# A change to a kernel

A Trainium2 kernel in Tile. Each change is traced through the code before it is run; then its result is given, and at the end why.

## The inputs

From the reference program:

~~~python
D_MODEL = 1024
BATCH = 1
SEQ = 1024
DEPTH = 1
DEC_BATCH = 8
DEC_SEQ = 8
PAST_LEN = 8192
PAGE_SIZE = 128
MIX_WIDTH = D_MODEL
A_GROUPS = 4
A_WIDTH = MIX_WIDTH // 2
A_CH = A_WIDTH // A_GROUPS
CHUNK = 128
R_HEADS = 4
R_WIDTH = MIX_WIDTH - A_WIDTH
R_DK = R_WIDTH // R_HEADS
R_DV = R_WIDTH // R_HEADS
RET_CHUNK = 128
ROPE_BASE = 10000.0
IN_WIDTH = 2 * A_WIDTH + 4 * R_WIDTH
N_MEM = 256
CA_HEADS = 4
CA_DH = D_MODEL // CA_HEADS
PEER_HEADS = 8
PEER_KEYS = 128
PEER_EXPERTS = PEER_KEYS * PEER_KEYS
PEER_TOPK = 16
PEER_DKEY = 256
PEER_DHALF = PEER_DKEY // 2
PEER_BLOCK = 128
ALPHA = (2 * DEPTH) ** 0.25
BETA = (8 * DEPTH) ** -0.25
LN_EPS = 1e-5
kernel_name = 'hybrid_gmlp_retention_peer_step'
_first_inputs = setup_inputs
_narrow_inputs = setup_inputs
~~~

The reference program's inputs, by name, type and shape:

~~~text
x_prompt: float32 [1, 1024, 1024]
x_sample: float32 [8, 8, 1024]
mem_prompt: float32 [1, 256, 1024]
cache_mem_k: float32 [1, 8, 256, 4, 256]
cache_mem_v: float32 [1, 8, 256, 4, 256]
state_ret: float32 [1, 8, 4, 128, 128]
w_in: float32 [1, 1024, 3072]
w_s: float32 [1, 4, 128, 128]
b_s: float32 [1, 4, 128]
gate_ln_g: float32 [1, 4, 128]
gate_ln_b: float32 [1, 4, 128]
ret_gn_g: float32 [1, 4, 128]
ret_gn_b: float32 [1, 4, 128]
w_o: float32 [1, 1024, 1024]
ln1_g: float32 [1, 1024]
ln1_b: float32 [1, 1024]
ca_wq: float32 [1, 1024, 1024]
ca_wk: float32 [1, 1024, 1024]
ca_wv: float32 [1, 1024, 1024]
ca_wo: float32 [1, 1024, 1024]
ln2_g: float32 [1, 1024]
ln2_b: float32 [1, 1024]
peer_wq: float32 [1, 1024, 2048]
peer_subkeys: float32 [1, 8, 2, 128, 128]
peer_u: float32 [1, 16384, 1024]
peer_v: float32 [1, 16384, 1024]
ln3_g: float32 [1, 1024]
ln3_b: float32 [1, 1024]
~~~

## The kernel

This version passes the check below.

~~~python
from contextlib import ExitStack
import numpy as np
import concourse.bass as bass
import concourse.tile as tile
from concourse import mybir
from concourse._compat import with_exitstack
F32 = mybir.dt.float32
F32R = mybir.dt.float32r
I32 = mybir.dt.int32
U32 = mybir.dt.uint32
AF = mybir.ActivationFunctionType
ALU = mybir.AluOpType
AX = mybir.AxisListType
D = 1024
NT = 8
SMP = 8
KB = 8
QK = 2
ALPHA = 2.0 ** 0.25
EPS = 1e-5
GAM = [1.0 - 2.0 ** (-5.0 - h) for h in range(4)]
BATCHES = [[0], [1, 2], [3, 8], [4, 5], [6, 7]]
NWB = 5
NG = 6
LAG = 3
NFL = 5
GT = [0, 1, 2, 3, 8]
DT = [4, 5, 6, 7]
FB = 2
COST_G = 2.2
NEG = -3.0e38
def rows(t):
    return 64 if t == SMP else 128
C_OFF = {}
def _consts():
    f = np.float32
    i = np.arange(128, dtype=np.float64)
    cols = []
    off = [0]
    def put(name, a):
        a = np.asarray(a, np.float64).astype(f)
        full = np.zeros((128, int(np.prod(a.shape[1:]))), f)
        full[: a.shape[0]] = a.reshape(a.shape[0], -1)
        C_OFF[name] = (off[0], full.shape[1])
        off[0] += full.shape[1]
        cols.append(full)
    put("ident", np.eye(128))
    inv = (f(1.0) / (f(10000.0) ** (np.arange(64, dtype=f) / f(64)))).astype(f)
    pos = np.zeros((9, 128), f)
    for t in range(8):
        pos[t] = np.arange(128) + 128 * t
    pos[8] = 8192 + np.arange(128) % 8
    ang = (pos[:, :, None] * inv[None, None, :]).astype(f)
    global ROT
    ROT = np.ascontiguousarray(np.stack([np.cos(ang), np.sin(ang)], 2).reshape(9, 128, 128).astype(f))
    g = np.array(GAM)
    s = i[:64] % 8
    bb = i[:64] // 8
    put("qd", np.stack([g[None] ** (i[:, None] + 1), np.pad(g[None] ** (s[:, None] + 1), ((0, 64), (0, 0)))], 1))
    put("kd", np.stack([g[None] ** (127 - i[:, None]), np.pad(g[None] ** (7 - s[:, None]), ((0, 64), (0, 0)))], 1))
    m = (i[None, :] >= i[:, None])[:, None, :] * g[None, :, None] ** (-(i[:, None, None] + 1))
    put("mask", m)
    ms = ((s[None, :] >= s[:, None]) & (bb[None, :] == bb[:, None]))[:, None, :] * g[None, :, None] ** (-(s[:, None, None] + 1))
    put("mask_s", ms)
    put("tri", (i[None, :] >= i[:, None]) * 1.0)
    put("tri_s", ((s[None, :] >= s[:, None]) & (bb[None, :] == bb[:, None])) * 1.0)
    put("bm", (bb[:, None] == np.arange(8)[None]) * 1.0)
    put("iota", np.tile(np.arange(128.0)[None], (128, 1)))
    put("i16", np.tile(np.arange(16.0)[None], (128, 1)))
    return np.concatenate(cols, 1)
CONST = _consts()
class Weights:
    def __init__(self, nc, pool, seq, src):
        self.nc, self.pool, self.seq, self.src = nc, pool, seq, src
        self.tiles = {}
        self.loaded = 0
        self.done = 0
        self.load()
    def load(self):
        while self.loaded < len(self.seq) and self.loaded < self.done + NWB:
            name, c, q = self.seq[self.loaded]
            w = self.pool.tile([128, QK, 512], F32, name="w", tag="w", bufs=NWB)
            self.nc.sync.dma_start(w, self.src[name][c, q])
            self.tiles[self.loaded] = w
            self.loaded += 1
    def mm(self, i, p, lT, last):
        for k in range(KB):
            u = (KB // QK) * i + k // QK
            self.nc.tensor.matmul(p, lhsT=lT(k), rhs=self.tiles[u][:, k % QK, :], start=k == 0, stop=k == KB - 1)
            if last and k % QK == QK - 1:
                del self.tiles[u]
                self.done += 1
                self.load()
@with_exitstack
def body(ctx: ExitStack, tc: tile.TileContext, a):
    nc = tc.nc
    pg = ctx.enter_context(tc.tile_pool(name="pg", bufs=1))
    pc = ctx.enter_context(tc.tile_pool(name="pc", bufs=1, space=bass.MemoryType.PSUM))
    dr = ctx.enter_context(tc.tile_pool(name="dr", bufs=1, space=bass.MemoryType.DRAM))
    ctx.enter_context(tc.manual_schedule())
    fctx = ExitStack()
    sb = fctx.enter_context(tc.tile_pool(name="sb", bufs=1))
    ps = fctx.enter_context(tc.tile_pool(name="ps", bufs=1, space=bass.MemoryType.PSUM))
    def T(shape, tag, bufs=1, dt=F32):
        return sb.tile(shape, dt, name=tag, tag=tag, bufs=bufs)
    def TG(shape, tag, bufs=1, dt=F32):
        return pg.tile(shape, dt, name=tag, tag=tag, bufs=bufs)
    def MM():
        return ps.tile([128, 512], F32, name="mm", tag="mm", bufs=3)
    def SM():
        return ps.tile([128, 512], F32, name="sm", tag="sm", bufs=3)
    def bc(ap1d, n, P=128):
        return bass.AP(tensor=ap1d.tensor, offset=ap1d.offset, ap=[[0, P], [1, n]])
    cst = TG([128, CONST.shape[1]], "cst")
    nc.scalar.dma_start(cst, a["const"])
    def C(name, P=128):
        o, n = C_OFF[name]
        return cst[:P, o:o + n]
    ident = C("ident")
    i16 = C("i16")
    iota = C("iota")
    gsc = dr.tile([16, 128, 128, 32], F32, name="gsc")
    x2Td = {t: dr.tile([128, 8, 128], F32, name=f"x2T{t}") for t in DT}
    qdv = C("qd").rearrange("p (t h) -> p t h", t=2)
    kdv = C("kd").rearrange("p (t h) -> p t h", t=2)
    maskv = C("mask").rearrange("p (h i) -> p h i", h=4)
    maskv_s = C("mask_s").rearrange("p (h i) -> p h i", h=4)
    seq = []
    plan = []
    for bi, batch in enumerate(BATCHES):
        for name, n in (("w_in", 6), ("wk", 2), ("wv", 2), ("w_o", 2), ("wq", 2), ("wo", 2), ("pq", 4)):
            if name in ("wk", "wv") and bi:
                continue
            for c in range(n):
                plan.append((bi, name, c))
                for q in range(KB // QK):
                    seq.append((name, c, q))
    wsT = T([128, 4, 128], "wsT")
    wsS = T([64, 4, 64], "wsS")
    bsT = T([128, 4], "bsT")
    bsS = T([64, 4], "bsS")
    memkT = T([128, 8, 256], "memkT")
    memv = T([128, 2, 1024], "memv")
    S = T([128, 4, 128], "S")
    gl = T([128, 4, 512], "gl")
    diag = None
    mhalf = TG([128, 1], "mhalf")
    nc.vector.memset(mhalf, -0.5)
    def load_small():
        nc.scalar.dma_start(wsT, a["wsT"])
        nc.scalar.dma_start(wsS, a["wsS"])
        nc.scalar.dma_start(bsT, a["bsT"])
        nc.scalar.dma_start(bsS, a["bsS"])
        for j, n in enumerate(("gate_ln_g", "gate_ln_b", "ret_gn_g", "ret_gn_b")):
            nc.scalar.dma_start(gl[:, j, :], bc(a[n], 512))
        nc.vector.tensor_tensor(wsT, wsT, C("tri").unsqueeze(1).to_broadcast([128, 4, 128]), op=ALU.mult)
        nc.vector.tensor_tensor(wsS, wsS, C("tri_s", 64).unsqueeze(1).to_broadcast([64, 4, 64]), op=ALU.mult)
        nc.vector.memset(S, 0.0)
    done = {}
    st = {}
    def stats(src, P, n, tag):
        b = TG([128, 2, 6], "bn_" + tag, 2)
        w = min(n, 512)
        for j in range(n // w):
            nc.vector.bn_stats(b[:P, j, :], src[:, j * w:(j + 1) * w])
        mv = TG([128, 4], "mv_" + tag, 3)
        nc.vector.bn_aggr(mv[:P, 0:2], b[:P, :n // w, :].rearrange("p a b -> p (a b)"))
        nc.vector.tensor_scalar(mv[:P, 2:3], mv[:P, 1:2], EPS, None, op0=ALU.add)
        nc.gpsimd.tensor_tensor(mv[:P, 2:3], mv[:P, 2:3], mhalf[:P], op=ALU.pow)
        nc.vector.scalar_tensor_tensor(mv[:P, 3:4], mv[:P, 0:1], -1.0, mv[:P, 2:3], op0=ALU.mult, op1=ALU.mult)
        return mv
    def norm(out, src, mv, P):
        nc.scalar.activation(out, src, AF.Identity, bias=mv[:P, 3:4], scale=mv[:P, 2:3])
    def transposes(src, P, n):
        p = SM()
        for j in range(n):
            nc.tensor.transpose(p[:, j * P:(j + 1) * P], src[:P, j * 128:(j + 1) * 128], ident[:P, :P])
        return p
    def post_gate(t, c, p):
        P = rows(t)
        uv = T([128, 512], "g1", 3)
        nc.scalar.activation(uv[:P], p[:P], AF.Gelu_apprx_tanh)
        van = uv[:, 256:512]
        for j in range(2):
            g = 2 * c + j
            mv = stats(uv[:P, 256 + j * 128:384 + j * 128], P, 128, "g")
            norm(van[:P, j * 128:(j + 1) * 128], uv[:P, 256 + j * 128:384 + j * 128], mv, P)
        nc.vector.tensor_mul(van[:P], van[:P], gl[:P, 0, c * 256:(c + 1) * 256])
        nc.vector.tensor_add(van[:P], van[:P], gl[:P, 1, c * 256:(c + 1) * 256])
        if t == SMP:
            nc.scalar.dma_start(a["gv_out"][:, c * 256:(c + 1) * 256], van[:64])
        yield
        m = SM()
        w, b = (wsS, bsS) if t == SMP else (wsT, bsT)
        for j in range(2):
            g = 2 * c + j
            nc.tensor.matmul(m[:P, j * 128:(j + 1) * 128], lhsT=w[:, g, :], rhs=van[:P, j * 128:(j + 1) * 128],
                             start=True, stop=True)
        for j in range(2):
            g = 2 * c + j
            nc.vector.scalar_tensor_tensor(st["cat", t][:P, g * 128:(g + 1) * 128], m[:P, j * 128:(j + 1) * 128],
                                           b[:, g:g + 1], uv[:P, j * 128:(j + 1) * 128], op0=ALU.add, op1=ALU.mult)
        yield
    def post_ret(t, h, p):
        P = rows(t)
        smp = t == SMP
        kind = int(smp)
        r = T([128, 5, 128], "ret", 3)
        q, k, v, sg, kd = (r[:P, j, :] for j in range(5))
        nc.scalar.activation(v, p[:P, 256:384], AF.Copy)
        th = T([128, 128], "th", 2)
        nc.scalar.activation(th[:P], p[:P, 384:512], AF.Tanh, scale=0.5)
        co, si = st["rot", t][:P, 0:64], st["rot", t][:P, 64:128]
        tm = T([128, 2, 2, 64], "rt", 1)
        for j, dst, sc in ((0, q, qdv[:P, kind, h:h + 1]), (1, k, 128.0 ** -0.5)):
            x1 = p[:P, j * 128:j * 128 + 64]
            x2 = p[:P, j * 128 + 64:j * 128 + 128]
            stt = nc.vector.scalar_tensor_tensor
            stt(tm[:P, j, 0, :], x2, sc, si, op0=ALU.mult, op1=ALU.mult)
            stt(tm[:P, j, 1, :], x1, sc, si, op0=ALU.mult, op1=ALU.mult)
            stt(dst[:, 0:64], x1, sc, co, op0=ALU.mult, op1=ALU.mult)
            stt(dst[:, 64:128], x2, sc, co, op0=ALU.mult, op1=ALU.mult)
            nc.vector.tensor_sub(dst[:, 0:64], dst[:, 0:64], tm[:P, j, 0, :])
            nc.vector.tensor_add(dst[:, 64:128], dst[:, 64:128], tm[:P, j, 1, :])
        nc.vector.scalar_tensor_tensor(sg, th[:P], 1.0, p[:P, 384:512], op0=ALU.add, op1=ALU.mult)
        nc.scalar.activation(kd, k, AF.Copy, scale=kdv[:P, kind, h:h + 1])
        yield
        tp = SM()
        nc.tensor.transpose(tp[:, 0:P], q, ident[:P, :P])
        nc.tensor.transpose(tp[:, 128:128 + P], k, ident[:P, :P])
        qk = T([128, 2, 128], "g2", 3)
        nc.scalar.activation(qk[:, :, :P], tp[:, :256].rearrange("p (a b) -> p a b", a=2)[:, :, :P], AF.Copy)
        if smp:
            big = T([128, 4096], "big")
            S8, vm, sn = (big[:, j * 1024:(j + 1) * 1024].rearrange("p (b e) -> p b e", b=8) for j in range(3))
            dg = big[:, 3072:3648]
            nc.vector.memset(dg, 0.0)
            nc.sync.dma_start(S8, a["state"].rearrange("(b h) p e -> h p b e", h=4)[h])
            nc.vector.tensor_copy(dg.rearrange("p (b x) -> p b x", x=72)[:, :, 0:8],
                                  tp[:, :64].rearrange("p (b x) -> p b x", x=8))
            nc.vector.tensor_tensor(vm[:64], v.unsqueeze(1).to_broadcast([64, 8, 128]),
                                    C("bm", 64).unsqueeze(2).to_broadcast([64, 8, 128]), op=ALU.mult)
        yield
        ip = SM()
        nc.tensor.matmul(ip[:P, :P], lhsT=qk[:, 1, :P], rhs=qk[:, 0, :P], start=True, stop=True)
        im = T([128, 128], "im", 2)
        nc.vector.tensor_mul(im[:P, :P], ip[:P, :P], (maskv_s if smp else maskv)[:P, h, :])
        yield
        op = SM()
        nc.tensor.matmul(op[:P, :128], lhsT=im[:P, :P], rhs=v, start=True, stop=False)
        if smp:
            for b in range(8):
                nc.tensor.matmul(op[:P, :128], lhsT=dg[:, b * 64:b * 64 + 64], rhs=S8[:, b, :],
                                 start=False, stop=b == 7)
            for j in range(2):
                kv = SM()
                nc.tensor.matmul(kv, lhsT=kd, rhs=vm[:64, 4 * j:4 * j + 4, :].rearrange("p a b -> p (a b)"),
                                 start=True, stop=True)
                nc.vector.scalar_tensor_tensor(sn[:, 4 * j:4 * j + 4, :].rearrange("p a b -> p (a b)"),
                                               S8[:, 4 * j:4 * j + 4, :].rearrange("p a b -> p (a b)"), GAM[h] ** 8, kv,
                                               op0=ALU.mult, op1=ALU.add)
            nc.scalar.dma_start(a["rs_out"].rearrange("(b h) p e -> h p b e", h=4)[h], sn)
        else:
            nc.tensor.matmul(op[:P, :128], lhsT=qk[:, 0, :], rhs=S[:, h, :], start=False, stop=True)
            kv = SM()
            nc.tensor.matmul(kv[:, :128], lhsT=kd, rhs=v, start=True, stop=True)
            nc.vector.scalar_tensor_tensor(S[:, h, :], S[:, h, :], GAM[h] ** 128, kv[:, :128], op0=ALU.mult,
                                           op1=ALU.add)
            if t == NT - 1:
                nc.scalar.dma_start(a["rp_out"][h], S[:, h, :])
        mv = stats(op[:P, :128], P, 128, "r")
        on = T([128, 128], "on", 2)
        norm(on[:P], op[:P, :128], mv, P)
        nc.vector.tensor_mul(on[:P], on[:P], gl[:P, 2, h * 128:(h + 1) * 128])
        nc.vector.tensor_add(on[:P], on[:P], gl[:P, 3, h * 128:(h + 1) * 128])
        nc.vector.scalar_tensor_tensor(st["cat", t][:P, 512 + h * 128:640 + h * 128], sg, 0.5, on[:P], op0=ALU.mult,
                                       op1=ALU.mult)
        yield
    def to_aT(src, t, key):
        P = rows(t)
        aT = T([128, 8, 128], "aT", 3)
        st[key, t] = aT
        for j in range(2):
            p = transposes(src[:, j * 512:(j + 1) * 512], P, 4)
            dst = aT[:, 4 * j:4 * j + 4, :P]
            nc.scalar.activation(dst, p[:, :4 * P].rearrange("p (a b) -> p a b", a=4), AF.Copy)
    def post_cat(t):
        to_aT(st.pop(("cat", t)), t, "catT")
        yield
    def xslice(t):
        return a["xs"] if t == SMP else a["xp"][t * 128:(t + 1) * 128, :]
    def post_res(t, c, p, key, res, which):
        P = rows(t)
        if c == 0:
            if res is None:
                x = T([128, 1024], "nat", 4)
                nc.sync.dma_start(x[:P], xslice(t))
                st["res", t] = x
            else:
                st["res", t] = st.pop((res, t))
            st["pre", t] = T([128, 1024], "nat", 4)
        pre = st["pre", t]
        nc.vector.scalar_tensor_tensor(pre[:P, c * 512:(c + 1) * 512], st["res", t][:P, c * 512:(c + 1) * 512], ALPHA,
                                       p[:P], op0=ALU.mult, op1=ALU.add)
        if c == 0:
            yield
            return
        del st["res", t], st["pre", t]
        mv = stats(pre[:P], P, 1024, "l")
        norm(pre[:P], pre[:P], mv, P)
        g = st["ln", which]
        nc.vector.tensor_mul(pre[:P], pre[:P], g[:P, 0, :])
        nc.vector.tensor_add(pre[:P], pre[:P], g[:P, 1, :])
        if key == "x2":
            x2 = dr.tile([P, 1024], F32, name=f"x2d{t}")
            nc.sync.dma_start(x2, pre[:P])
            done["x2", t] = x2
        else:
            st[key, t] = pre
        yield
        to_aT(pre[:P], t, key + "T")
        if key == "x2" and t in DT:
            nc.sync.dma_start(x2Td[t], st["x2T", t])
        yield
    def load_ln(which):
        g = T([128, 2, 1024], "lng", 1)
        for j, n in enumerate("gb"):
            nc.sync.dma_start(g[:, j, :], bc(a[f"ln{which}_{n}"], 1024))
        st["ln", which] = g
    def softmax(sc, P):
        mx = T([128, 4], "mx", 2)
        nc.vector.tensor_reduce(mx[:P, 0:2], sc[:P].rearrange("p (h m) -> p h m", h=2), axis=AX.X, op=ALU.max,
                                negate=True)
        p = T([128, 512], "g3", 3)
        for j in range(2):
            nc.scalar.activation(p[:P, j * 256:(j + 1) * 256], sc[:P, j * 256:(j + 1) * 256], AF.Exp,
                                 bias=mx[:P, j:j + 1], accum_out=mx[:P, 2 + j:3 + j])
        nc.vector.reciprocal(mx[:P, 2:4], mx[:P, 2:4])
        for j in range(2):
            nc.vector.tensor_scalar(p[:P, j * 256:(j + 1) * 256], p[:P, j * 256:(j + 1) * 256], mx[:P, 2 + j:3 + j], None,
                                    op0=ALU.mult)
        return p
    def post_att(t, c, p):
        P = rows(t)
        qc = T([128, 512], "g1", 3)
        nc.scalar.activation(qc[:P], p[:P], AF.Copy, scale=1.0 / 16.0)
        yield
        tp = transposes(qc[:P], P, 4)
        qT = T([128, 4, 128], "g2", 3)
        nc.scalar.activation(qT, tp.rearrange("p (a b) -> p a b", a=4), AF.Copy)
        yield
        sc = SM()
        for j in range(4):
            nc.tensor.matmul(sc[:, (j // 2) * 256:(j // 2 + 1) * 256], lhsT=qT[:, j, :], rhs=memkT[:, 4 * c + j, :],
                             start=j % 2 == 0, stop=j % 2 == 1)
        pr = softmax(sc, P)
        yield
        tp = transposes(pr[:P], P, 4)
        pT = T([128, 4, 128], "g4", 2)
        nc.scalar.activation(pT, tp.rearrange("p (a b) -> p a b", a=4), AF.Copy)
        if c == 0:
            st["caT", t] = T([128, 8, 128], "aT", 3)
        yield
        cp = SM()
        for d in range(4):
            for mb in range(2):
                nc.tensor.matmul(cp[:, d * 128:(d + 1) * 128],
                                 lhsT=memv[:, mb, c * 512 + d * 128:c * 512 + (d + 1) * 128],
                                 rhs=pT[:, (d // 2) * 2 + mb, :], start=mb == 0, stop=mb == 1)
        nc.scalar.activation(st["caT", t][:, 4 * c:4 * c + 4, :P], cp[:, :4 * P].rearrange("p (a b) -> p a b", a=4),
                             AF.Copy)
        yield
    def post_att_s(c, p):
        t = SMP
        big = T([128, 4096], "big")
        ring = [big[:, j * 512:(j + 1) * 512].rearrange("p (a b) -> p a b", a=2) for j in range(5)]
        dg = big[:, 2560:3712].rearrange("p (d x) -> p d x", d=2)
        nc.vector.memset(dg, 0.0)
        dgv = dg.rearrange("p d (b x) -> p d b x", x=72)[:, :, :, 0:8]
        qc = T([128, 512], "g1", 3)
        nc.scalar.activation(qc[:64], p[:64], AF.Copy, scale=1.0 / 16.0)
        if c == 0:
            st["caT", t] = T([128, 8, 128], "aT", 3)
        tp = transposes(qc[:64], 64, 4)
        qT = T([128, 4, 128], "g2", 3)
        nc.scalar.activation(qT[:, :, :64], tp[:, :256].rearrange("p (a b) -> p a b", a=4), AF.Copy)
        sc = SM()
        for h in range(2):
            nc.vector.tensor_copy(dgv, qT[:, 2 * h:2 * h + 2, :64].rearrange("p d (b x) -> p d b x", x=8))
            for b in range(8):
                kb = ring[(8 * h + b) % 5]
                nc.sync.dma_start(kb, a["ckT"][b, 2 * c + h])
                for j in range(2):
                    nc.tensor.matmul(sc[:64, h * 256:(h + 1) * 256], lhsT=dg[:, j, b * 64:b * 64 + 64], rhs=kb[:, j, :],
                                     start=b == 0 and j == 0, stop=b == 7 and j == 1)
        pr = softmax(sc, 64)
        tp = transposes(pr[:64], 64, 4)
        pT = T([128, 4, 128], "g4", 2)
        nc.scalar.activation(pT[:, :, :64], tp[:, :256].rearrange("p (a b) -> p a b", a=4), AF.Copy)
        cp = SM()
        for h in range(2):
            nc.vector.tensor_copy(dgv, pT[:, 2 * h:2 * h + 2, :64].rearrange("p d (b x) -> p d b x", x=8))
            for b in range(8):
                vb = ring[(16 + 8 * h + b) % 5]
                nc.sync.dma_start(vb, a["cv"][b].rearrange("(mb p) d -> p mb d", p=128)[:, :, c * 512 + h * 256:c * 512 + h * 256 + 256])
                for mb in range(2):
                    nc.tensor.matmul(cp[:64, h * 256:(h + 1) * 256], lhsT=dg[:, mb, b * 64:b * 64 + 64], rhs=vb[:, mb, :],
                                     start=b == 0 and mb == 0, stop=b == 7 and mb == 1)
        ca = T([128, 512], "g1", 3)
        nc.scalar.activation(ca[:64], cp[:64], AF.Copy)
        cp = transposes(ca[:64], 64, 4)
        nc.scalar.activation(st["caT", t][:, 4 * c:4 * c + 4, :64], cp[:, :256].rearrange("p (a b) -> p a b", a=4), AF.Copy)
        yield
    def post_peer(t, c, p, sub):
        P = rows(t)
        dn = t in DT
        if c == 0:
            st["eid", t] = T([128, 2, 128], "eid", 2)
            if dn:
                done["gw", t] = T([128, 128], "gwd", 2)
            else:
                done["gw", t] = TG([128, 128], "gw", NFL)
                done["ix", t] = TG([128, 128], "ix", NFL, I32)
                done["ixT", t] = TG([128, 128], "ixT", NFL, I32)
        q = T([128, 512], "g1", 3)
        nc.scalar.activation(q[:P], p[:P], AF.Copy)
        yield
        tp = transposes(q[:P], P, 4)
        qT = T([128, 4, 128], "g2", 3)
        nc.scalar.activation(qT[:, :, :P], tp[:, :4 * P].rearrange("p (a b) -> p a b", a=4), AF.Copy)
        yield
        sp = SM()
        for j in range(4):
            nc.tensor.matmul(sp[:P, j * 128:(j + 1) * 128], lhsT=qT[:, j, :P], rhs=sub[:, j, :], start=True,
                             stop=True)
        s = T([128, 512], "g3", 3)
        nc.scalar.activation(s[:P], sp[:P], AF.Copy)
        yield
        sv = T([128, 4, 16], "sv", 2)
        si = T([128, 4, 16], "si", 2, U32)
        for j in range(4):
            x = s[:P, j * 128:(j + 1) * 128]
            nc.vector.max(sv[:P, j, 0:8], x)
            nc.vector.max_index(si[:P, j, 0:8], sv[:P, j, 0:8], x)
            nc.vector.match_replace(x, sv[:P, j, 0:8], x, NEG)
            nc.vector.max(sv[:P, j, 8:16], x)
            nc.vector.max_index(si[:P, j, 8:16], sv[:P, j, 8:16], x)
            if j == 1:
                yield
        sif = T([128, 4, 16], "sif", 2)
        nc.vector.tensor_copy(sif[:P], si[:P])
        yield
        cd = T([128, 2, 256], "g4", 2)
        svv = sv[:P].rearrange("p (h c) e -> p h c e", c=2)
        for j in range(2):
            nc.vector.tensor_tensor(cd[:P, j].rearrange("p (x y) -> p x y", x=16),
                                    svv[:, j, 0, :].unsqueeze(2).to_broadcast([P, 16, 16]),
                                    svv[:, j, 1, :].unsqueeze(1).to_broadcast([P, 16, 16]), op=ALU.add)
        fv = T([128, 2, 16], "fv", 2)
        fi = T([128, 2, 16], "fi", 2, U32)
        for j in range(2):
            x = cd[:P, j]
            nc.vector.max(fv[:P, j, 0:8], x)
            nc.vector.max_index(fi[:P, j, 0:8], fv[:P, j, 0:8], x)
            nc.vector.match_replace(x, fv[:P, j, 0:8], x, NEG)
            nc.vector.max(fv[:P, j, 8:16], x)
            nc.vector.max_index(fi[:P, j, 8:16], fv[:P, j, 8:16], x)
        yield
        ab = T([128, 2, 2, 16], "ab", 2, U32)
        nc.vector.tensor_scalar(ab[:P, 0], fi[:P], 4, None, op0=ALU.logical_shift_right)
        nc.vector.tensor_scalar(ab[:P, 1], fi[:P], 15, None, op0=ALU.bitwise_and)
        abf = T([128, 2, 2, 16], "abf", 2)
        nc.vector.tensor_copy(abf[:P], ab[:P])
        ij = T([128, 2, 2, 16], "ij", 2)
        siv = sif[:P].rearrange("p (h c) e -> p c h e", c=2)
        for w in range(2):
            oh = T([128, 2, 16, 16], "oh", 1)
            nc.vector.tensor_tensor(oh[:P].rearrange("p h e x -> p (h e) x"),
                                    abf[:P, w].rearrange("p h e -> p (h e)").unsqueeze(2).to_broadcast([P, 32, 16]),
                                    i16[:P].unsqueeze(1).to_broadcast([P, 32, 16]), op=ALU.is_equal)
            for j in range(2):
                nc.vector.tensor_tensor(oh[:P, j], oh[:P, j], siv[:, w, j, :].unsqueeze(1).to_broadcast([P, 16, 16]),
                                        op=ALU.mult)
            nc.vector.tensor_reduce(ij[:P, w], oh[:P], axis=AX.X, op=ALU.add)
        eid = st["eid", t]
        if dn:
            nc.vector.tensor_copy(eid[:, :, c * 32:(c + 1) * 32].rearrange("p c (h e) -> p c h e", h=2), ij)
        else:
            nc.vector.scalar_tensor_tensor(eid[:P, 0, c * 32:(c + 1) * 32].rearrange("p (h e) -> p h e", h=2), ij[:P, 0],
                                           128.0, ij[:P, 1], op0=ALU.mult, op1=ALU.add)
            nc.vector.tensor_copy(done["ix", t][:P, c * 32:(c + 1) * 32], eid[:P, 0, c * 32:(c + 1) * 32])
        gw = done["gw", t]
        sm = T([128, 4], "smx", 2)
        nc.vector.tensor_scalar(sm[:P, 0:2], fv[:P, :, 0], -1.0, None, op0=ALU.mult)
        for j in range(2):
            nc.scalar.activation(gw[:P, c * 32 + j * 16:c * 32 + j * 16 + 16], fv[:P, j, :], AF.Exp, bias=sm[:P, j:j + 1],
                                 accum_out=sm[:P, 2 + j:3 + j])
        nc.vector.reciprocal(sm[:P, 2:4], sm[:P, 2:4])
        for j in range(2):
            nc.vector.tensor_scalar(gw[:P, c * 32 + j * 16:c * 32 + j * 16 + 16],
                                    gw[:P, c * 32 + j * 16:c * 32 + j * 16 + 16], sm[:P, 2 + j:3 + j], None, op0=ALU.mult)
        done["u", t, c] = True
        yield
        if c == 3 and dn:
            tp = SM()
            for j, src in enumerate((eid[:, 0, :], eid[:, 1, :], gw)):
                nc.tensor.transpose(tp[:, j * 128:(j + 1) * 128], src, ident)
            kt = T([128, 3, 128], "kt", 2)
            nc.scalar.activation(kt, tp[:, :384].rearrange("p (a b) -> p a b", a=3), AF.Copy)
            yield
            n = DT.index(t)
            while st.get("gsl"):
                yield
            st["gsl"] = True
            for q in range(4):
                gs = T([128, 128, 32], "big")
                for tt in range(0, 32, 4):
                    g4 = SM()
                    for r in range(4):
                        tok = q * 32 + tt + r
                        oh = T([128, 2, 128], "ohd", 4)
                        nc.vector.tensor_scalar(oh[:, 0, :], iota, kt[:, 1, tok:tok + 1], None, op0=ALU.is_equal)
                        nc.vector.tensor_scalar(oh[:, 1, :], iota, kt[:, 0, tok:tok + 1], kt[:, 2, tok:tok + 1],
                                                op0=ALU.is_equal, op1=ALU.mult)
                        nc.tensor.matmul(g4[:, r * 128:(r + 1) * 128], lhsT=oh[:, 0, :], rhs=oh[:, 1, :], start=True,
                                         stop=True)
                    nc.scalar.activation(gs[:, :, tt:tt + 4].rearrange("p i t -> p t i"),
                                         g4.rearrange("p (t i) -> p t i", t=4), AF.Copy)
                    if tt % 8 == 4:
                        yield
                nc.sync.dma_start(gsc[4 * n + q], gs)
            st["gsl"] = False
        elif c == 3:
            tp = SM()
            nc.tensor.transpose(tp[:, :P], eid[:P, 0, :], ident[:P, :P])
            nc.vector.tensor_copy(done["ixT", t][:, :P], tp[:, :P])
            done["v", t] = True
        yield
    active = []
    def add(t, g):
        active.append((t, g))
        step_all()
    def step_all():
        for e in list(active):
            try:
                next(e[1])
            except StopIteration:
                active.remove(e)
    def drain(t):
        while any(e[0] == t for e in active):
            step_all()
    def post_mem(which, c, mb, p):
        mk = T([128, 512], "g1", 3)
        nc.scalar.activation(mk, p, AF.Copy)
        nc.scalar.dma_start(a["mk_out" if which == "wk" else "mv_out"][mb * 128:(mb + 1) * 128, c * 512:(c + 1) * 512], mk)
        if which == "wv":
            nc.vector.tensor_copy(memv[:, mb, c * 512:(c + 1) * 512], mk)
            yield
            return
        yield
        tp = transposes(mk, 128, 4)
        nc.vector.tensor_copy(memkT[:, 4 * c:4 * c + 4, mb * 128:(mb + 1) * 128], tp.rearrange("p (a b) -> p a b", a=4))
        yield
    W = Weights(nc, sb, seq, a)
    def front():
        memT = T([128, 2, 8, 128], "big")
        for i, (bi, name, c) in enumerate(plan):
            batch = BATCHES[bi]
            if name == "w_in" and c == 0:
                while fin[0] + NFL < sum(1 for x in GT if x <= batch[-1]):
                    yield None
                for t in batch:
                    P = rows(t)
                    aT = T([128, 8, 128], "aT", 3)
                    nc.sync.dma_start(aT[:, :, :P], a["xsT"] if t == SMP else a["xpT"][t])
                    st["xT", t] = aT
                    st["cat", t] = T([128, 1024], "nat", 4)
                    st["rot", t] = T([128, 128], "rot", 3)
                    nc.scalar.dma_start(st["rot", t], a["rot"][t])
                if bi == 0:
                    load_small()
                    nc.sync.dma_start(memT, a["memT"].rearrange("m p k t -> p m k t"))
            if name == "pq":
                sub = T([128, 4, 128], "sub", 2)
                nc.sync.dma_start(sub, a["subT"][:, 4 * c:4 * c + 4, :])
            if name == "w_o" and c == 0:
                load_ln(1)
            if name == "wo" and c == 0:
                load_ln(2)
            if name in ("wk", "wv"):
                for mb in range(2):
                    p = MM()
                    W.mm(i, p, lambda k: memT[:, mb, k, :], mb == 1)
                    add("m", post_mem(name, c, mb, p))
                    yield 7.5
                continue
            if name == "wq" and c == 0:
                drain("m")
            for t in batch:
                P = rows(t)
                if c == 0:
                    if name == "w_o":
                        drain(t)
                        add(t, post_cat(t))
                    drain(t)
                key = {"w_in": "xT", "w_o": "catT", "wq": "x1T", "wo": "caT", "pq": "x2T"}[name]
                lT = st[key, t]
                p = MM()
                W.mm(i, p[:P], lambda k: lT[:, k, :P], t == batch[-1])
                if c == {"w_in": 5, "w_o": 1, "wq": 1, "wo": 1, "pq": 3}[name]:
                    del st[key, t]
                if name == "w_in":
                    add(t, post_gate(t, c, p) if c < 2 else post_ret(t, c - 2, p))
                elif name == "w_o":
                    add(t, post_res(t, c, p, "x1", None, 1))
                elif name == "wq":
                    add(t, post_att_s(c, p) if t == SMP else post_att(t, c, p))
                elif name == "wo":
                    add(t, post_res(t, c, p, "x2", "x1", 2))
                else:
                    add(t, post_peer(t, c, p, sub))
                yield 9.0
        while active:
            step_all()
            yield 3.0
    fin = [0]
    jobs = []
    for t in GT:
        P = rows(t)
        for k in range(128):
            jobs.append(("u", t, k))
        for r in range(32):
            for c in range(P // 32):
                jobs.append(("v", t, c * 32 + r))
    def finish(y, t, lg, lb):
        P = rows(t)
        mv = stats(y[:P], P, 1024, "y")
        norm(y[:P], y[:P], mv, P)
        nc.vector.tensor_mul(y[:P], y[:P], lg[:P])
        nc.vector.tensor_add(y[:P], y[:P], lb[:P])
        nc.scalar.dma_start(a["ys_out"] if t == SMP else a["yp_out"][t * 128:(t + 1) * 128, :], y[:P])
    def dense():
        ctx2 = ctx.enter_context(ExitStack())
        pd = ctx2.enter_context(tc.tile_pool(name="pd", bufs=1))
        pp = ctx2.enter_context(tc.tile_pool(name="pp", bufs=1, space=bass.MemoryType.PSUM))
        def TD(shape, tag, bufs=1, dt=F32):
            return pd.tile(shape, dt, name=tag, tag=tag, bufs=bufs)
        def split(hi, lo, raw):
            nc.scalar.activation(hi, raw, AF.Copy)
            nc.vector.tensor_tensor(lo, raw, hi.bitcast(F32), op=ALU.subtract)
        nd = len(DT)
        NB = 128
        xh = TD([128, 8, nd * 128], "xh", 1, F32R)
        xl = TD([128, 8, nd * 128], "xl", 1, F32R)
        raw, Uw, Vw, Gb = {}, {}, {}, {}
        NR = 2
        def load_u(i):
            if i < NB:
                raw["u", i] = TD([128, 8, 128], "ur", NR)
                nc.sync.dma_start(raw["u", i], a["Ud"][i])
        def load_v(i):
            if i < NB:
                raw["v", i] = TD([128, 1024], "vr", NR)
                nc.sync.dma_start(raw["v", i], a["V"][i * 128:(i + 1) * 128, :])
        def load_g(q):
            if q < NB // 4:
                Gb[q] = TD([128, 16, 4, 32], "G", 2)
                nc.sync.dma_start(Gb[q].rearrange("p g i t -> p g (i t)"),
                                  gsc[:, :, 4 * q:4 * q + 4, :].rearrange("g p i t -> p g (i t)"))
        def split_u(i):
            if i < NB:
                h, l = TD([128, 8, 128], "uh", 2, F32R), TD([128, 8, 128], "ul", 2, F32R)
                split(h, l, raw.pop(("u", i)))
                Uw[i] = (h, l)
                load_u(i + NR)
        def split_v(i):
            if i < NB:
                h, l = TD([128, 1024], "vh", FB + 1, F32R), TD([128, 1024], "vl", FB + 1, F32R)
                split(h, l, raw.pop(("v", i)))
                Vw[i] = (h, l)
                load_v(i + NR)
        lg, lb = TD([128, 1024], "lg"), TD([128, 1024], "lb")
        nc.sync.dma_start(lg, bc(a["ln3_g"], 1024))
        nc.sync.dma_start(lb, bc(a["ln3_b"], 1024))
        acc = []
        for n, t in enumerate(DT):
            r = TD([128, 1024], "vr", NR)
            r3 = r.rearrange("p (k t) -> p k t", k=8)
            nc.sync.dma_start(r3, x2Td[t])
            split(xh[:, :, n * 128:(n + 1) * 128], xl[:, :, n * 128:(n + 1) * 128], r3)
            y = TD([128, 1024], "acc", nd)
            nc.sync.dma_start(y, done["x2", t])
            acc.append(y)
        for i in range(NR):
            load_u(i)
            load_v(i)
        load_g(0)
        load_g(1)
        split_u(0)
        split_u(1)
        A = {}
        def do_h(i):
            h, l = Uw.pop(i)
            p = pp.tile([128, nd * 128], F32, name="h", tag="h", bufs=2)
            for k in range(8):
                for j, (w, x) in enumerate(((h, xh), (h, xl), (l, xh))):
                    nc.tensor.matmul(p, lhsT=w[:, k, :], rhs=x[:, k, :], start=k == 0 and j == 0, stop=k == 7 and j == 2)
            ga = TD([128, nd * 128], "ga", 2)
            nc.scalar.activation(ga, p, AF.Gelu_apprx_tanh)
            nc.vector.tensor_tensor(ga.rearrange("p (g t) -> p g t", t=32), ga.rearrange("p (g t) -> p g t", t=32),
                                    Gb[i // 4][:, :, i % 4, :], op=ALU.mult)
            ah, al = TD([128, nd * 128], "ah", 2 * FB, F32R), TD([128, nd * 128], "al", 2 * FB, F32R)
            split(ah, al, ga)
            A[i] = (ah, al)
            if i % 4 == 3:
                del Gb[i // 4]
                load_g(i // 4 + 2)
        for i in range(FB):
            do_h(i)
            split_u(i + 2)
            split_v(i)
            yield 5.5
        for f in range(NB // FB):
            for i in range((f + 1) * FB, (f + 2) * FB):
                if i < NB:
                    do_h(i)
                    split_u(i + 2)
                    yield 5.5
            for n, t in enumerate(DT):
                o = [pp.tile([128, 512], F32, name="o", tag="o", bufs=4) for _ in range(2)]
                for b in range(FB):
                    i = f * FB + b
                    for ia, iv in ((0, 0), (0, 1), (1, 0)):
                        for j in range(2):
                            nc.tensor.matmul(o[j], lhsT=A[i][ia][:, n * 128:(n + 1) * 128],
                                             rhs=Vw[i][iv][:, j * 512:(j + 1) * 512],
                                             start=b == 0 and ia + iv == 0, stop=b == FB - 1 and ia == 1)
                for j in range(2):
                    y = acc[n][:, j * 512:(j + 1) * 512]
                    nc.vector.scalar_tensor_tensor(y, y, ALPHA if f == 0 else 1.0, o[j], op0=ALU.mult, op1=ALU.add)
                if f == NB // FB - 1:
                    finish(acc[n], t, lg, lb)
                if n == nd - 1:
                    for b in range(FB):
                        del A[f * FB + b], Vw[f * FB + b]
                        split_v((f + 1) * FB + b)
                yield 2.8
    def main():
        yield from front()
        fctx.close()
        yield from dense()
    def gathers():
        Z = TG([128, 16, 64], "Z")
        nc.vector.memset(Z, 0.0)
        bufs = {}
        x2s = {}
        hd = {}
        comb = {}
        wT = {}
        fl = {}
        def use(m):
            kind, t, i = jobs[m]
            P = rows(t)
            g = bufs.pop(m)
            if kind == "u":
                if i == 0:
                    hd[t] = TG([128, 128], "hd", 1)
                nc.vector.tensor_tensor_reduce(out=g[:P], in0=g[:P], in1=x2s[t][:P], scale=1.0, scalar=0.0, op0=ALU.mult,
                                               op1=ALU.add, accum_out=hd[t][:P, i:i + 1])
                if i == 127:
                    nc.scalar.activation(hd[t][:P], hd[t][:P], AF.Gelu_apprx_tanh)
                    nc.vector.tensor_mul(hd[t][:P], hd[t][:P], done["gw", t][:P])
                    tp = pc.tile([128, 512], F32, name="cb", tag="cb", bufs=2)
                    nc.tensor.transpose(tp[:, :P], hd[t][:P], ident[:P, :P])
                    wT[t] = TG([128, 128], "wT", 1)
                    nc.vector.tensor_copy(wT[t][:, :P], tp[:, :P])
            else:
                c, r = i // 32, i % 32
                if i == 0:
                    comb[t] = [pc.tile([128, 512], F32, name="cb", tag="cb", bufs=2) for _ in range(2)]
                z = (r % 4) * 4
                if c == 0:
                    nc.vector.tensor_copy(Z[:, z:z + P // 32, 31], wT[t][:, :P].rearrange("p (c r) -> p r c", r=32)[:, r, :])
                for n in range(2):
                    nc.tensor.matmul(comb[t][n][32 * c:32 * c + 32, :], lhsT=Z[:, z + c, 31 - r:63 - r], rhs=g[:, n * 512:(n + 1) * 512],
                                     start=r == 0, stop=r == 31, tile_position=(0, 32 * c))
                if i == P - 16:
                    fl[t] = TG([128, 1024], "fy")
                    nc.sync.dma_start(fl[t][:P], done["x2", t])
                if i == P - 1:
                    fin[0] += 1
                    y = fl.pop(t)
                    lg, lb = TG([128, 1024], "gbuf", NG), TG([128, 1024], "gbuf", NG)
                    nc.sync.dma_start(lg, bc(a["ln3_g"], 1024))
                    nc.sync.dma_start(lb, bc(a["ln3_b"], 1024))
                    for n in range(2):
                        nc.vector.scalar_tensor_tensor(y[:P, n * 512:(n + 1) * 512], y[:P, n * 512:(n + 1) * 512], ALPHA,
                                                       comb[t][n][:P], op0=ALU.mult, op1=ALU.add)
                    finish(y, t, lg, lb)
        for m in range(len(jobs) + LAG):
            if m < len(jobs):
                kind, t, i = jobs[m]
                P = rows(t)
                need = ("u", t, i // 32) if kind == "u" else ("v", t)
                while need not in done:
                    yield None
                if kind == "u" and i == 0:
                    x2s[t] = TG([128, 1024], "x2g", 1)
                    nc.sync.dma_start(x2s[t][:P], done["x2", t])
                g = TG([128, 1024], "gbuf", NG)
                bufs[m] = g
                if kind == "u":
                    nc.gpsimd.indirect_dma_start(out=g[:P], out_offset=None, in_=a["U"],
                                                 in_offset=bass.IndirectOffsetOnAxis(ap=done["ix", t][:P, i:i + 1], axis=0))
                else:
                    nc.gpsimd.indirect_dma_start(out=g, out_offset=None, in_=a["V"],
                                                 in_offset=bass.IndirectOffsetOnAxis(ap=done["ixT", t][:, i:i + 1], axis=0))
            if m >= LAG:
                use(m - LAG)
            yield COST_G
    clocks = {"f": 0.0, "g": 0.0}
    gens = {"f": main(), "g": gathers()}
    while gens:
        n = min(gens, key=lambda s: clocks[s])
        try:
            d = next(gens[n])
        except StopIteration:
            del gens[n]
            continue
        if d is None:
            clocks[n] = max([clocks[o] for o in gens if o != n]) + 1e-3
        else:
            clocks[n] += d
def _w(w, n):
    w = w.reshape(KB // QK, QK, 128, n, 512)
    return np.ascontiguousarray(w.transpose(3, 0, 2, 1, 4))
def kernel(**inp):
    import concourse.bacc as _bacc
    import concourse.tile as _tile
    from concourse.bass_utils import run_bass_kernel_spmd as _run
    x = {k: np.asarray(v) for k, v in inp.items()}
    w_in = x["w_in"][0]
    A = np.arange(1024).reshape(2, 4, 128)
    R = np.arange(1024, 3072).reshape(4, 4, 128)
    cols = np.concatenate([np.concatenate([A[0, 2 * c], A[0, 2 * c + 1], A[1, 2 * c], A[1, 2 * c + 1]]) for c in range(2)]
                          + [R[:, h].reshape(-1) for h in range(4)])
    ins = {
        "const": CONST,
        "rot": ROT,
        "xp": x["x_prompt"][0],
        "xs": x["x_sample"].reshape(64, D),
        "xpT": x["x_prompt"][0].reshape(8, 128, 8, 128).transpose(0, 3, 2, 1),
        "xsT": x["x_sample"].reshape(64, 8, 128).transpose(2, 1, 0),
        "memT": x["mem_prompt"][0].reshape(2, 128, 8, 128).transpose(0, 3, 2, 1),
        "ckT": x["cache_mem_k"][0].reshape(8, 256, 4, 2, 128).transpose(0, 2, 4, 3, 1),
        "cv": x["cache_mem_v"][0].reshape(8, 256, D),
        "state": x["state_ret"][0].reshape(32, 128, 128),
        "w_in": _w(w_in[:, cols], 6),
        "wsT": x["w_s"][0].transpose(2, 0, 1),
        "wsS": np.tile(x["w_s"][0][:, :8, :8], (1, 8, 8)).transpose(2, 0, 1),
        "bsT": x["b_s"][0].T,
        "bsS": np.tile(x["b_s"][0][:, :8], (1, 8)).T,
        "subT": x["peer_subkeys"][0].reshape(16, 128, 128).transpose(2, 0, 1),
        "U": x["peer_u"][0],
        "V": x["peer_v"][0],
        "Ud": x["peer_u"][0].reshape(128, 128, 8, 128).transpose(0, 3, 2, 1),
    }
    for n in ("gate_ln_g", "gate_ln_b", "ret_gn_g", "ret_gn_b", "ln1_g", "ln1_b", "ln2_g", "ln2_b", "ln3_g", "ln3_b"):
        ins[n] = x[n].reshape(-1)
    for n, s, k in (("w_o", "w_o", 2), ("wq", "ca_wq", 2), ("wk", "ca_wk", 2), ("wv", "ca_wv", 2), ("wo", "ca_wo", 2),
                    ("pq", "peer_wq", 4)):
        ins[n] = _w(x[s][0], k)
    outs = {"yp_out": (1024, D), "ys_out": (64, D), "mk_out": (256, D), "mv_out": (256, D), "rp_out": (4, 128, 128),
            "rs_out": (32, 128, 128), "gv_out": (64, 512)}
    nc = _bacc.Bacc("TRN2", target_bir_lowering=False, num_devices=1)
    arrays, args = {}, {}
    for n, v in ins.items():
        v = np.ascontiguousarray(v)
        arrays[f"in_{n}_dram"] = v
        args[n] = nc.dram_tensor(f"in_{n}_dram", v.shape, mybir.dt.from_np(v.dtype), kind="ExternalInput").ap()
    for n, s in outs.items():
        args[n] = nc.dram_tensor(f"{n}_dram", s, F32, kind="ExternalOutput").ap()
    with _tile.TileContext(nc) as tc:
        body(tc, args)
    r = _run(nc, [arrays], core_ids=[0]).results[0]
    g = {n: r[f"{n}_dram"] for n in outs}
    return (g["yp_out"].reshape(1, 1024, D), g["ys_out"].reshape(8, 8, D), g["mk_out"].reshape(1, 1, 256, 4, 256),
            g["mv_out"].reshape(1, 1, 256, 4, 256), g["rp_out"].reshape(1, 1, 4, 128, 128),
            g["rs_out"].reshape(1, 8, 4, 128, 128), g["gv_out"].reshape(1, 8, 8, 4, 128))
~~~

## The check

Each version is built for the chip and then run in the instruction-level simulator with its race detector on. The run must end, and the outputs must be finite and agree with the reference within bounds. A version can fail by a data race, a semaphore race, a deadlock, NaN or inf, wrong values, a read of memory that it has not written, or a refusal by the build. The simulator fills memory that was never written with NaN and refuses most reads of bytes that still belong to an earlier tile. Tile gives a tile its slot at its first write; tiles of one tag take their slots in the order in which the code first writes them, while other ready work may be reordered; a deadlock over slots is found when the kernel is built.

## Change 1, to the kernel above

~~~diff
--- before.py
+++ after.py
@@ -91,6 +91,8 @@
                 del self.tiles[u]
                 self.done += 1
                 self.load()
+            if k % 2:
+                yield 2.2
 @with_exitstack
 def body(ctx: ExitStack, tc: tile.TileContext, a):
     nc = tc.nc
@@ -590,9 +592,9 @@
             if name in ("wk", "wv"):
                 for mb in range(2):
                     p = MM()
-                    W.mm(i, p, lambda k: memT[:, mb, k, :], mb == 1)
+                    yield from W.mm(i, p, lambda k: memT[:, mb, k, :], mb == 1)
                     add("m", post_mem(name, c, mb, p))
-                    yield 7.5
+                    yield 1.0
                 continue
             if name == "wq" and c == 0:
                 drain("m")
@@ -606,7 +608,7 @@
                 key = {"w_in": "xT", "w_o": "catT", "wq": "x1T", "wo": "caT", "pq": "x2T"}[name]
                 lT = st[key, t]
                 p = MM()
-                W.mm(i, p[:P], lambda k: lT[:, k, :P], t == batch[-1])
+                yield from W.mm(i, p[:P], lambda k: lT[:, k, :P], t == batch[-1])
                 if c == {"w_in": 5, "w_o": 1, "wq": 1, "wo": 1, "pq": 3}[name]:
                     del st[key, t]
                 if name == "w_in":
@@ -619,19 +621,20 @@
                     add(t, post_res(t, c, p, "x2", "x1", 2))
                 else:
                     add(t, post_peer(t, c, p, sub))
-                yield 9.0
+                yield 1.5
         while active:
             step_all()
             yield 3.0
     fin = [0]
     jobs = []
-    for t in GT:
-        P = rows(t)
-        for k in range(128):
-            jobs.append(("u", t, k))
-        for r in range(32):
-            for c in range(P // 32):
-                jobs.append(("v", t, c * 32 + r))
+    vj = []
+    for t in GT + [None]:
+        uj = [("u", t, k) for k in range(128)] if t is not None else []
+        n = max(len(uj), len(vj))
+        for i in range(n):
+            for src in (uj, vj):
+                jobs += src[i * len(src) // n:(i + 1) * len(src) // n]
+        vj = [("v", t, c * 32 + r) for r in range(32) for c in range(rows(t) // 32)] if t is not None else []
     def finish(y, t, lg, lb):
         P = rows(t)
         mv = stats(y[:P], P, 1024, "y")
@@ -705,6 +708,8 @@
             for k in range(8):
                 for j, (w, x) in enumerate(((h, xh), (h, xl), (l, xh))):
                     nc.tensor.matmul(p, lhsT=w[:, k, :], rhs=x[:, k, :], start=k == 0 and j == 0, stop=k == 7 and j == 2)
+                if k % 2 and k < 7:
+                    yield 1.35
             ga = TD([128, nd * 128], "ga", 2)
             nc.scalar.activation(ga, p, AF.Gelu_apprx_tanh)
             nc.vector.tensor_tensor(ga.rearrange("p (g t) -> p g t", t=32), ga.rearrange("p (g t) -> p g t", t=32),
@@ -716,16 +721,16 @@
                 del Gb[i // 4]
                 load_g(i // 4 + 2)
         for i in range(FB):
-            do_h(i)
+            yield from do_h(i)
             split_u(i + 2)
             split_v(i)
-            yield 5.5
+            yield 1.35
         for f in range(NB // FB):
             for i in range((f + 1) * FB, (f + 2) * FB):
                 if i < NB:
-                    do_h(i)
+                    yield from do_h(i)
                     split_u(i + 2)
-                    yield 5.5
+                    yield 1.35
             for n, t in enumerate(DT):
                 o = [pp.tile([128, 512], F32, name="o", tag="o", bufs=4) for _ in range(2)]
                 for b in range(FB):
@@ -735,6 +740,8 @@
                             nc.tensor.matmul(o[j], lhsT=A[i][ia][:, n * 128:(n + 1) * 128],
                                              rhs=Vw[i][iv][:, j * 512:(j + 1) * 512],
                                              start=b == 0 and ia + iv == 0, stop=b == FB - 1 and ia == 1)
+                    if b < FB - 1:
+                        yield 1.4
                 for j in range(2):
                     y = acc[n][:, j * 512:(j + 1) * 512]
                     nc.vector.scalar_tensor_tensor(y, y, ALPHA if f == 0 else 1.0, o[j], op0=ALU.mult, op1=ALU.add)
@@ -744,7 +751,7 @@
                     for b in range(FB):
                         del A[f * FB + b], Vw[f * FB + b]
                         split_v((f + 1) * FB + b)
-                yield 2.8
+                yield 1.4
     def main():
         yield from front()
         fctx.close()
~~~

### Trace

1. The hunks in order.
 - `Weights.mm` becomes a generator with `yield 2.2` after odd k. It touches tag "w" (5 slots) and the "mm" PSUM tile.
 - The wk/wv and per-tile calls become `yield from W.mm(...)`, and their closing yields shrink.
 - `jobs` is rebuilt: the u jobs of one tile are interleaved with the v jobs of the previous tile. Tags used there include "gbuf" (6), "x2g" (1), "hd" (1), "wT" (1), "cb" (2 PSUM), "fy" (1).
 - `do_h` becomes a generator (tags "h", "ga", "ah", "al", "G"), called through `yield from`.
 - The "o" loop gains `yield 1.4` between b = 0 and b = 1.

2. Can a suspended `W.mm` see changed operands? `lambda k: lT[:, k, :P]` is evaluated late, but `front` itself is suspended inside the same `yield from`, so `lT`, `P` and `mb` stay put. k runs 0..7, with yields after 1, 3, 5, 7. At k=1 with `last`, the unit is deleted, `done` rises and the next load is issued, all before the yield. The order of "w" tiles is unchanged. Closed.

3. May gather matmuls fall inside an open accumulation group? The "mm" tile and the "cb" tiles are separate 2 KiB tiles, one bank each. The Trainium skill's PSUM page confines a first matmul's bit clearing to its own bank and quadrants. A combine matmul between k=1 and k=2 therefore leaves the "mm" group's bits alone. The same holds for "h" and "o". Closed.

4. Does `do_h` as a generator lose a call? Both uses have `yield from`. `if k % 2 and k < 7` yields at k = 1, 3, 5; then `ga` is made, `A[i]` is set and G is advanced before the call returns, so `split_u(i + 2)` keeps its place. In the o loop FB=2, so the yield comes only after b=0. `A[i]` and `Vw[i]` are deleted only after n=3. Closed.

5. Job order by hand.
 - Block t=0: `vj` is empty, n=128, so jobs 0..127 are u0..u127 of tile 0.
 - Block t=1: n=128, and the inner loop takes `uj` before `vj`. Job 128 is u0(1), 129 is v first(0), 130 is u1(1), and so on; job 382 is u127(1), job 383 is the last v of tile 0 (r=31, c=3, i=127).
 - Blocks 2, 3 and 8 repeat this. Tile 8 has 64 v jobs, which fall in the block `None`: n=64, empty u slices.
 - Every job appears once, and v(t) follows all u(t). No job is lost.

6. Could producers starve? u(t) waits for `done["u", t, c]` and yields None, as before. The front's guard is `fin[0] + NFL < count`: the count reaches at most 5 and NFL is 5, so it never holds even with fin=0. Python generation does not stall. Closed.

7. Are "hd", "wT" and Z safe? hd[1] is first written in use(u0(1)), after use(u127(0)), which transposes hd[0]. wT[0] is last read by the Z copy at r=31, c=0, job 128+2*124+1 = 377. wT[1] is written by use(382). Z slots change only at c == 0 and in the same v order. The program order leaves no reader of wT[0] behind. Closed.

8. "gbuf": at use(m-3), gathers m-3..m are present, and a finish adds lg and lb, making six. NG=6, the same peak as before. Closed.

9. "x2g" has one slot. At m=128, `x2s[t] = TG([128, 1024], "x2g", 1)` and its DMA are written for tile 1. With LAG = 3, use(125), use(126) and use(127) have not yet been emitted; each reads `x2s[0]` in `tensor_tensor_reduce`. The new tile's first write therefore needs a release that follows instructions still to come in the code. In the old order 128 v jobs separated the two. Is this a cycle? The DMA sits on the sync queue and the reads on VectorE, and use(125..127) need gathers 125..127 from GpSimd, none of which needs the new x2. Per-engine queues alone allow it; an emitter that keeps the whole written order does not.

10. "cb" has two PSUM slots. tp(0) takes slot 0 at use(127). use(129) makes comb[0]: slot 1, and slot 0 after `tensor_copy(wT[t][:, :P], tp[:, :P])`. Both stay live until `scalar_tensor_tensor(... comb[t][n][:P] ...)` at i == P - 1, that is use(383). use(382), one job earlier, executes `tp = pc.tile(... tag="cb", bufs=2)` and `nc.tensor.transpose(tp[:, :P], hd[t][:P], ...)`. This third live tile needs comb[0][0] or comb[0][1] to be released.

11. Follow that wait. The release needs the VectorE read in use(383), which needs the matmul pair of v127(0). Those matmuls stand after the transpose on the same TensorE stream. The transpose waits for the release, the release waits for matmuls behind it. On an in-order TensorE stream this is a cycle. The skill's tensor page says MATMULs start and complete in program order, with only LDWEIGHTS pulled ahead, so the chip cannot break it.

12. Could the scheduler lift v127(0)'s matmuls over the transpose? They need comb[0], Z and gather 383, and not tp, so they are ready work in principle. But the body enters `tc.manual_schedule()`, and the code hand-places every emission with `clocks`; its slot counts (w refilled after use, gbuf exactly 4 + 2) fit the written order. The implementation of that context is not printed. With written order kept, step 9 is already stuck at job 128 and step 11 at job 382. With free reordering both would resolve.

13. Weighing. The generator edits close. Values stay right wherever the schedule completes: the same sums into the same tiles, and no unwritten read was found. The fault met first is slot exhaustion: "x2g" at the turn from tile 0 to tile 1, then "cb", where the transpose precedes the last combine matmuls of the previous tile on one engine. Under the written order that `manual_schedule` indicates, the forecast is a deadlock over slots found at build; the remaining doubt is whether ready work is allowed past the blocked instructions.

Verdict before the run: it deadlocks (chance of passing: 21 in 100).

### Result

The version deadlocked.

~~~text
DeadlockException: Deadlock detected!
Tile cb_8375 (needed by I-8376, InstMatmult from kernel.py::781) is waiting for a slot of tag 'cb' (without tag= or offset=, a tile's tag is its name) of pool 'pc' (bufs=2); all of that tag's slots are held by cb_3390, cb_3391.
If the tiles on a line above must be live at the same time, raise bufs= for their tag or give some of them another tag.
  line 890, in kernel: with _tile.TileContext(nc) as tc:
~~~

## Trying a fix

Steps 10 and 11 found it: cb_8375 is tile 1's transpose `tp` at use(382); cb_3390 and cb_3391 are comb[0], released only by use(383). The pair order here is to put v127(0) before u127(1). Step 9's early "x2g" write is the same slip and moves into `use`.

~~~diff
--- before.py
+++ after.py
@@ -633,5 +633,5 @@
         n = max(len(uj), len(vj))
         for i in range(n):
-            for src in (uj, vj):
+            for src in (vj, uj):
                 jobs += src[i * len(src) // n:(i + 1) * len(src) // n]
         vj = [("v", t, c * 32 + r) for r in range(32) for c in range(rows(t) // 32)] if t is not None else []
@@ -773,4 +773,6 @@
                 if i == 0:
                     hd[t] = TG([128, 128], "hd", 1)
+                    x2s[t] = TG([128, 1024], "x2g", 1)
+                    nc.sync.dma_start(x2s[t][:P], done["x2", t])
                 nc.vector.tensor_tensor_reduce(out=g[:P], in0=g[:P], in1=x2s[t][:P], scale=1.0, scalar=0.0, op0=ALU.mult,
                                                op1=ALU.add, accum_out=hd[t][:P, i:i + 1])
@@ -812,7 +814,4 @@
                 while need not in done:
                     yield None
-                if kind == "u" and i == 0:
-                    x2s[t] = TG([128, 1024], "x2g", 1)
-                    nc.sync.dma_start(x2s[t][:P], done["x2", t])
                 g = TG([128, 1024], "gbuf", NG)
                 bufs[m] = g
~~~

Job 382 is now v127(0), so the reads of comb[0] are written before job 383 asks for `tp`; comb[1] follows the copy into `wT`. The "x2g" tile is first written after all earlier u uses. Slot counts and space totals stay the same, with "gbuf" still peaking at six. The remaining risk is a later fault hidden by the first, perhaps in the generators or the dense phase, which is judged small. Chance of passing: 88 in 100.

The patched version passed the check.

The pass confirms that placing v127(0) before u127(1) cures the build fault, though the patched version was not run on a chip. Calling the "x2g" write "the same slip" is not borne out: its DMA waits on the sync queue and its readers run on VectorE. That hunk, not tested alone, adds more order than the message asked for and gives up the early load of x2; the interleaving stays.

## Why change 1 failed

The message shows a third tile of the two-slot tag "cb" waiting while both slots are held. The rule is that, where the engines keep the written order as under `manual_schedule`, a tile cannot be placed when the release of every slot of its tag depends, directly or through other engines, on instructions queued behind the one that waits for the slot. Here both stand on TensorE: the last matmuls into comb[0] come after the transpose. The kernel before the change was protected by its order: every v job of a tile came before the next tile's u127, so the pair was always released before the next transpose was written.

On a chip. The build stops while the instructions are being ordered, so no program exists and nothing reaches a chip.

The trace in hindsight. The forecast was right, and for the right cause: steps 10 and 11 decided it, and their job numbers recount correctly.

Step 12 is false in "With written order kept, step 9 is already stuck at job 128", and step 13 in "The fault met first is slot exhaustion: "x2g"". The message names only "cb". The `x2s` DMA is on the sync queue, while the reads of use 125 to 127 are on VectorE, so its wait does not by itself block them, as step 9 had noted of per-engine queues.

Step 12 also rested on `manual_schedule`, whose body is not printed; "With free reordering both would resolve" was a guess, not run.

To carry over. When two job streams are interleaved, list for each tag with few slots which tiles are live at each allocation, and check that the release of a slot does not depend, directly or through other engines, on an instruction queued behind the one that waits for that slot.
